# Expert down projection for the middle expert pairs: split-precision weights and activations, with a re-planned SBUF tag ring and a halved activation stage

A Trainium2 kernel in Tile, reviewed for correctness before it was run.

## The reference

~~~python
import jax, jax.numpy as jnp
from jax import lax
import numpy as np
D_MODEL = 1024
BATCH = 1
SEQ = 256
DEPTH = 1
CHUNK = 64
QBLOCK = 128
SB_HEADS = 8
SB_HEAD_DIM = 64
SB_WIDTH = SB_HEADS * SB_HEAD_DIM
HG_HEADS = 8
HG_KDIM = 64
HG_VDIM = 64
HG_WIDTH = HG_HEADS * HG_KDIM
HG_VWIDTH = HG_HEADS * HG_VDIM
N_BRANCHES = 2
N_GROUPS = 4
EXPERTS_PER_GROUP = 4
N_EXPERTS = N_GROUPS * EXPERTS_PER_GROUP
TOP_K_INNER = 2
D_EXPERT = 512
IN_COLS = 3 * SB_WIDTH + 2 * HG_WIDTH + 2 * HG_VWIDTH + N_BRANCHES * D_MODEL
EPS = 1e-6
kernel_name = 'hybrid_stickbreak_hgrn2_hmoe'
def rmsnorm(x, g):
    xf = x.astype(jnp.float32)
    var = jnp.mean(xf * xf, axis=-1, keepdims=True)
    return (xf * lax.rsqrt(var + EPS) * g.astype(jnp.float32)).astype(x.dtype)
def stick_breaking_attention(q, k, v):
    b, h, s, dh = q.shape
    nb = s // QBLOCK
    scale = dh ** -0.5
    key_pos = jnp.arange(s)
    q_blocks = q.reshape(b, h, nb, QBLOCK, dh).transpose(2, 0, 1, 3, 4)
    def one_block(args):
        q_blk, blk = args
        z = jnp.einsum('bhqd,bhkd->bhqk', q_blk, k, preferred_element_type=jnp.float32) * scale
        q_pos = blk * QBLOCK + jnp.arange(QBLOCK)
        mask = key_pos[None, :] < q_pos[:, None]
        log_beta = jax.nn.log_sigmoid(z)
        log_keep = jnp.where(mask, jax.nn.log_sigmoid(-z), 0.0)
        later = jnp.concatenate([log_keep[..., 1:], jnp.zeros_like(log_keep[..., :1])], axis=-1)
        log_survive = lax.cumsum(later, axis=3, reverse=True)
        a = jnp.where(mask, jnp.exp(log_beta + log_survive), 0.0)
        return jnp.einsum('bhqk,bhkd->bhqd', a.astype(v.dtype), v)
    out = lax.map(one_block, (q_blocks, jnp.arange(nb)))
    return out.transpose(1, 2, 0, 3, 4).reshape(b, h, s, dh)
def hgrn2_chunk_scan(q, k, log_f, v):
    b, s, h, dk = q.shape
    dv = v.shape[-1]
    nc = s // CHUNK
    def to_chunks(t):
        return t.reshape(b, nc, CHUNK, h, t.shape[-1]).transpose(1, 0, 3, 2, 4)
    causal = jnp.tril(jnp.ones((CHUNK, CHUNK), dtype=bool))
    def step(state, xs):
        qc, kc, gc, vc = xs
        cum = jnp.cumsum(gc, axis=2)
        diff = cum[:, :, :, None, :] - cum[:, :, None, :, :]
        decay = jnp.exp(jnp.where(causal[:, :, None], diff, -jnp.inf))
        scores = jnp.einsum('bhtk,bhsk,bhtsk->bhts', qc, kc, decay)
        o = (jnp.einsum('bhts,bhsv->bhtv', scores, vc)
             + jnp.einsum('bhtk,bhkv->bhtv', qc * jnp.exp(cum), state))
        last = cum[:, :, -1, :]
        state = (state * jnp.exp(last)[..., None]
                 + jnp.einsum('bhsk,bhsv->bhkv', kc * jnp.exp(last[:, :, None, :] - cum), vc))
        return state, o
    init = jnp.zeros((b, h, dk, dv), jnp.float32)
    _, out = lax.scan(step, init, (to_chunks(q), to_chunks(k), to_chunks(log_f), to_chunks(v)))
    return out.transpose(1, 0, 3, 2, 4).reshape(b, s, h, dv)
def mixer_sublayer(x, ln1_g, w_in, w_branch_sb, w_branch_hg, hg_norm_g, lb, w_out):
    f32 = jnp.float32
    bsz, s, _ = x.shape
    h = rmsnorm(x, ln1_g)
    proj = h @ w_in
    widths = [SB_WIDTH] * 3 + [HG_WIDTH] * 2 + [HG_VWIDTH] * 2 + [D_MODEL]
    splits = np.cumsum(widths).tolist()
    q_sb, k_sb, v_sb, q_hg, f_hg, i_hg, g_hg, gate_sb, gate_hg = jnp.split(proj, splits, axis=-1)
    def sb_heads(t):
        return t.reshape(bsz, s, SB_HEADS, SB_HEAD_DIM).transpose(0, 2, 1, 3)
    y_sb = stick_breaking_attention(sb_heads(q_sb), sb_heads(k_sb), sb_heads(v_sb))
    y_sb = y_sb.transpose(0, 2, 1, 3).reshape(bsz, s, SB_WIDTH)
    f = lb + (1.0 - lb) * jax.nn.sigmoid(f_hg.astype(f32))
    def hg_heads(t):
        return t.reshape(bsz, s, HG_HEADS, -1)
    o = hgrn2_chunk_scan(hg_heads(jax.nn.silu(q_hg.astype(f32))), hg_heads(1.0 - f),
                         hg_heads(jnp.log(f)), hg_heads(i_hg.astype(f32)))
    o = o * lax.rsqrt(jnp.mean(o * o, axis=-1, keepdims=True) + EPS)
    o = o.reshape(bsz, s, HG_VWIDTH) * hg_norm_g.astype(f32) * jax.nn.silu(g_hg.astype(f32))
    y_hg = o.astype(x.dtype)
    merged = (jax.nn.sigmoid(gate_sb) * (y_sb @ w_branch_sb)
              + jax.nn.sigmoid(gate_hg) * (y_hg @ w_branch_hg))
    return x + merged @ w_out
def hier_moe(h, w_rg, b_rg, w_re, b_re, w_gate, w_up, w_down):
    f32 = jnp.float32
    bsz, s, d = h.shape
    t = h.reshape(-1, d)
    n = t.shape[0]
    g_logits = (t @ w_rg).astype(f32) + b_rg.astype(f32)
    p_group = jax.nn.softmax(g_logits, axis=-1)
    g_idx = jnp.argmax(g_logits, axis=-1)
    w_grp = jnp.take_along_axis(p_group, g_idx[:, None], axis=1)
    e_logits = ((t @ w_re).astype(f32) + b_re.astype(f32)).reshape(n, N_GROUPS, EXPERTS_PER_GROUP)
    in_group = jnp.take_along_axis(e_logits, g_idx[:, None, None], axis=1)[:, 0]
    top_v, top_i = lax.top_k(in_group, TOP_K_INNER)
    w_sel = jax.nn.softmax(top_v, axis=-1) * w_grp
    expert_ids = g_idx[:, None] * EXPERTS_PER_GROUP + top_i
    combine = jnp.sum(jax.nn.one_hot(expert_ids, N_EXPERTS, dtype=f32) * w_sel[..., None], axis=1)
    y = jnp.zeros((n, d), f32)
    for e in range(N_EXPERTS):
        a = jax.nn.silu(t @ w_gate[e]) * (t @ w_up[e])
        y = y + combine[:, e:e + 1] * (a @ w_down[e]).astype(f32)
    return y.astype(h.dtype).reshape(bsz, s, d)
def setup_inputs(seed: int = 0) -> dict:
    key = jax.random.key(seed)
    ks = jax.random.split(key, 17)
    f32 = jnp.float32
    def nrm(k, shape, scale):
        return jax.random.normal(k, shape, f32) * scale
    return {
        'x': nrm(ks[0], (BATCH, SEQ, D_MODEL), 1.0),
        'ln1_g': 1.0 + nrm(ks[1], (DEPTH, D_MODEL), 0.02),
        'w_in': nrm(ks[2], (DEPTH, D_MODEL, IN_COLS), D_MODEL ** -0.5),
        'w_branch_sb': nrm(ks[3], (DEPTH, SB_WIDTH, D_MODEL), SB_WIDTH ** -0.5),
        'w_branch_hg': nrm(ks[4], (DEPTH, HG_VWIDTH, D_MODEL), HG_VWIDTH ** -0.5),
        'hg_norm_g': 1.0 + nrm(ks[5], (DEPTH, HG_VWIDTH), 0.02),
        'hg_lb_logits': nrm(ks[6], (DEPTH + 1, HG_WIDTH), 0.1),
        'w_out': nrm(ks[7], (DEPTH, D_MODEL, D_MODEL), D_MODEL ** -0.5),
        'ln2_g': 1.0 + nrm(ks[8], (DEPTH, D_MODEL), 0.02),
        'w_router_group': nrm(ks[9], (DEPTH, D_MODEL, N_GROUPS), D_MODEL ** -0.5),
        'b_router_group': nrm(ks[10], (DEPTH, N_GROUPS), 0.01),
        'w_router_expert': nrm(ks[11], (DEPTH, D_MODEL, N_EXPERTS), D_MODEL ** -0.5),
        'b_router_expert': nrm(ks[12], (DEPTH, N_EXPERTS), 0.01),
        'w_exp_gate': nrm(ks[13], (DEPTH, N_EXPERTS, D_MODEL, D_EXPERT), D_MODEL ** -0.5),
        'w_exp_up': nrm(ks[14], (DEPTH, N_EXPERTS, D_MODEL, D_EXPERT), D_MODEL ** -0.5),
        'w_exp_down': nrm(ks[15], (DEPTH, N_EXPERTS, D_EXPERT, D_MODEL), D_EXPERT ** -0.5),
        'final_g': 1.0 + nrm(ks[16], (D_MODEL,), 0.02),
    }
def reference(x, ln1_g, w_in, w_branch_sb, w_branch_hg, hg_norm_g, hg_lb_logits, w_out, ln2_g,
              w_router_group, b_router_group, w_router_expert, b_router_expert,
              w_exp_gate, w_exp_up, w_exp_down, final_g):
    lb_all = jnp.cumsum(jax.nn.softmax(hg_lb_logits.astype(jnp.float32), axis=0), axis=0)
    for l in range(DEPTH):
        x = mixer_sublayer(x, ln1_g[l], w_in[l], w_branch_sb[l], w_branch_hg[l], hg_norm_g[l],
                           lb_all[l], w_out[l])
        x = x + hier_moe(rmsnorm(x, ln2_g[l]), w_router_group[l], b_router_group[l],
                         w_router_expert[l], b_router_expert[l],
                         w_exp_gate[l], w_exp_up[l], w_exp_down[l])
    return rmsnorm(x, final_g)
_drawn_inputs = setup_inputs
def setup_inputs(seed=0):
    import zlib
    import numpy as np
    out = dict(_drawn_inputs(seed))
    spreads = {}
    factors = {'hg_norm_g': 5.07,
     'hg_lb_logits': 3.515,
     'ln2_g': 3.441,
     'b_router_group': 5.835,
     'b_router_expert': 6.584,
     'final_g': 2.864}
    for name, (base, spread) in spreads.items():
        noise = np.random.default_rng([zlib.crc32(name.encode()), seed]).standard_normal(out[name].shape)
        drawn = base * np.exp(spread * noise) if base else spread * noise
        out[name] = __import__('jax').numpy.asarray(drawn.astype(out[name].dtype))
    for name, factor in factors.items():
        out[name] = (out[name] * factor).astype(out[name].dtype)
    return out
~~~

## The kernel before

This version passed the check below.

Parts that the change does not touch are left out, as marked.

~~~python
import contextlib
from contextlib import ExitStack
import concourse.bass as bass
import concourse.tile as tile
from concourse import mybir
from concourse.masks import make_identity
from concourse._compat import with_exitstack
F32 = mybir.dt.float32
F32R = mybir.dt.float32r
BF16 = mybir.dt.bfloat16
I32 = mybir.dt.int32
AF = mybir.ActivationFunctionType
ALU = mybir.AluOpType
AX = mybir.AxisListType
PSUM = bass.MemoryType.PSUM
P = 128
NTOK = 256
D = 1024
KT = D // P
NE = 16
DE = 512
CAP = 64
EPS = 1e-6
THRESH = CAP
@with_exitstack
def hybrid_kernel(ctx: ExitStack, tc: tile.TileContext, x, ln1_g, w_in, w_bsb, w_bhg, hg_norm_g,
                  hg_lb, w_out, ln2_g, w_rg, b_rg, w_re, b_re, w_gate, w_up, w_down, final_g, out):
    nc = tc.nc
    cp = ctx.enter_context(tc.tile_pool(name="cp", bufs=1))
    bp = ctx.enter_context(tc.tile_pool(name="bp", bufs=1, reuse_waits="tile"))
    ps = ctx.enter_context(tc.tile_pool(name="ps", bufs=1, space=PSUM, reuse_waits="tile"))
# ... lines 32 to 38 left out
    def nosync(ins, after):
        tc.add_manual_dep(ins, after.name, mybir.DependencyInfo(
# ... lines 41 to 54 left out
    EXPLN, SIGM, SILU = "natural_log_exp_and_others", "sigmoid_and_others", "silu_and_others"
    ctx.enter_context(tc.manual_schedule(engines={mybir.EngineType.PE}))
    def blk(tag, shape, dt=F32, name=None):
        return bp.tile([P] + list(shape), dt, name=name or tag, tag=tag)
# ... lines 59 to 71 left out
    ident = cp.tile([P, P], F32, name="ident")
    make_identity(nc, ident)
    epst = cp.tile([P, 1], F32, name="epst")
    nc.vector.memset(epst, EPS)
    LV = [1, 2, 4, 8, 16, 32, 64]
# ... lines 77 to 79 left out
    tro = cp.tile([P, 2, P], F32R, name="tro")
# ... lines 81 to 106 left out
    iota1 = cp.tile([P, CAP], F32, name="iota1")
    nc.gpsimd.iota(iota1, [[1, CAP]], base=1, channel_multiplier=0,
                   allow_small_or_imprecise_dtypes=True)
    trib = cp.tile([P, P], BF16, name="trib")
    nc.gpsimd.memset(trib, 1.0)
    nc.gpsimd.affine_select(trib, trib, [[1, P]], ALU.is_gt, 0.0, base=0, channel_multiplier=-1)
    oneb = cp.tile([P, P], BF16, name="oneb")
    nc.vector.memset(oneb, 1.0)
    ltri = cp.tile([P, 4, 4], F32, name="ltri")
    nc.gpsimd.memset(ltri, 1.0)
    nc.gpsimd.affine_select(ltri, ltri, [[1, 4], [-1, 4]], ALU.is_gt, 0.0, base=0, channel_multiplier=0)
    def warm(n, tag):
        pw = ps.tile([P, P], F32, name="warm%d" % warm.n, tag=tag)
# ... lines 120 to 124 left out
    g1c = cp.tile([P, 8], F32, name="g1c")
    cols = cp.tile([P, 28], F32, name="cols")
    pcol = ps.tile([P, 32], F32, name="pcol", tag="D0")
# ... lines 128 to 130 left out
    def rms_scale(dst, ss, n, nm):
        v = cp.tile(list(ss.shape), F32, name="v_" + nm)
        y = cp.tile(list(ss.shape), F32, name="y_" + nm)
# ... lines 134 to 150 left out
    load.n = 0
    def split(raw, shape, k, pieces=1, pool=()):
        split.n += 1
        h = blk("sh%d" % (split.n % 2), shape, F32R, name="h%s" % k)
# ... lines 155 to 173 left out
    COLS = [8, 9, 6, 7, 12, 13, 0, 2, 1, 3]
    WIDE = [4, 10, 14, 16, 18, 20]
    NCH = len(COLS)
    NUN = NCH + 2 * len(WIDE)
# ... lines 178 to 190 left out
    ss1 = cp.tile([P, 2], F32, name="ss1")
# ... lines 192 to 199 left out
    pts = [ps.tile([P, 2, NTOK], F32, name="pt%d" % k2, tag=["B0", "B1", "C0", "C1"][k2]) for k2 in range(4)]
# ... lines 201 to 213 left out
    QZ = blk("m2", [4, 2, NTOK], name="QZ")
# ... lines 215 to 224 left out
    lb = cp.tile([P, 4], F32, name="lb")
    oml = cp.tile([P, 4], F32, name="oml")
    def vectors():
        pcol = ps.tile([P, 32], F32, name="pcol2", tag="D0")
# ... lines 229 to 232 left out
        lbm = cp.tile([P, 4], F32, name="lbm")
        nc.vector.tensor_max(lbm, cols[:, 0:4], cols[:, 4:8])
        lbe = cp.tile([P, 2, 4], F32, name="lbe")
# ... lines 236 to 244 left out
    def wide(n, t):
        g, kh = (n - NCH) // 2, (n - NCH) % 2
        wh, wl = chunks[n]
        if kh == 0:
            pps[g, t] = ps.tile([P, 512], F32, name="pv%d_%d" % (g, t), tag="A%d" % t)
# ... lines 250 to 257 left out
    def half(n, m):
        wh, wl = chunks[n]
        if m == 0:
            pps[n] = ps.tile([P, 2, 256], F32, name="pp%d" % n, tag="A%d" % (n % 2))
# ... lines 262 to 295 left out
    dg = cp.tile([P, 2, 8], F32, name="dg")
    E = {1: fE.rearrange("p a n -> p (a n)")}
    ebuf = m7[:, 1]
    def diag():
        pd = ps.tile([P, 2, 4, 2], F32, name="pd", tag="C0")
# ... lines 301 to 304 left out
        for t in range(2):
            nc.gpsimd.tensor_mul(at[:, t], ident[:, None, :].to_broadcast([P, 8, P]),
                                 dg[:, t, :, None].to_broadcast([P, 8, P]))
    def level(i):
        B = LV[i]
        n = 64 // B
        for t in range(2):
            pl = ps.tile([P, 4, 2, 64], F32, name="pl%d_%d" % (i, t), tag="C%d" % t)
# ... lines 313 to 334 left out
    def cross():
        for g in range(2):
            pl = ps.tile([P, 2, 2, P], F32, name="px%d" % g, tag="C%d" % g)
# ... lines 338 to 345 left out
    def hg_o(g):
        po = pos[g] = ps.tile([P, 2, NTOK], F32, name="po%d" % g, tag="C%d" % g)
# ... lines 348 to 356 left out
        s = slice(2 * g, 2 * g + 2)
        act(osb[:, 0, s], po, AF.Copy)
        nc.gpsimd.tensor_mul(osb[:, 1, s], osb[:, 0, s], osb[:, 0, s])
    def hg_m(g):
        s = slice(2 * g, 2 * g + 2)
        pm = ps.tile([P, 2, NTOK], F32, name="pm%d" % g, tag="B%d" % g)
        nc.tensor.matmul(pm, bones, osb[:, 1, s], start=True, stop=True)
        if not yhgs:
            yhgs.append([blk(tg, [4, NTOK], F32R, "yhg" + tg) for tg in ("yha", "yhb")])
        yhg = yhgs[0]
        rs, o = osb[:, 1, s], osb[:, 0, s]
        act(rs, pm, AF.Ln, bias=epst)
        act(rs, rs, AF.Exp, scale=-0.5)
        nt = blk("w%d" % g, [2, NTOK], name="nt%d" % g)
        act(nt, rs, AF.Square)
        nc.vector.scalar_tensor_tensor(nt, pm, EPS, nt, ALU.add, ALU.mult)
        nc.vector.scalar_tensor_tensor(rs, nt, -3.0, rs, ALU.add, ALU.mult)
        nc.gpsimd.tensor_mul(o, o, rs)
        nc.gpsimd.tensor_mul(o, o, sgt[:, s])
    def hg_y(g):
        s = slice(2 * g, 2 * g + 2)
        yhg, o = yhgs[0], osb[:, 0, s]
        act(yhg[0][:, s], o, AF.Copy)
        marks["dve"] = nc.vector.tensor_sub(yhg[1][:, s], o, yhg[0][:, s].bitcast(F32)).ins
    wks, us, zs = {}, {}, {}
    def sb_z(hp):
        wk = wks[hp] = blk("w%d" % (hp % 2), [2, 2, 384], name="sbw%d" % hp)
        us[hp] = [blk("yh" + "ab"[h], [2, 384], F32R, name="sbu%d%d" % (hp, h)) for h in range(2)]
        for h in range(2):
            zs[hp, h] = ps.tile([P, 384], F32, name="z%d_%d" % (hp, h), tag="B%d" % h)
# ... lines 387 to 391 left out
        for h in range(2):
            u, z = wk[:, h, 0], zs[hp, h]
            uh, ul = us[hp][h][:, 0], us[hp][h][:, 1]
            act(u, z, AF.Abs)
            act(u, u, AF.Exp, scale=-1.0)
            act(u, u, AF.Ln, bias=1.0)
            nc.vector.scalar_tensor_tensor(u, z, 0.0, u, ALU.max, ALU.add)
            for c0 in (0, 256):
                nc.gpsimd.affine_select(u[:, c0:c0 + P], u[:, c0:c0 + P], [[1, P]], ALU.is_gt, 0.0,
                                        base=0, channel_multiplier=-1)
            act(uh, u, AF.Copy)
            nc.vector.tensor_sub(ul, u, uh.bitcast(F32))
    def sb_t(hp):
# ... lines 405 to 417 left out
    def sb_av(hp):
        py = ps.tile([P, NTOK], F32, name="py%d" % hp, tag="D0")
        for kt, q0, c0, st in ((0, 0, 0, True), (1, P, 256, False)):
            for h in range(2):
                hd = 2 * hp + h
                nc.tensor.matmul(py[h * 64:h * 64 + 64, q0:256], vv[:, 0, kt, hd * 64:hd * 64 + 64],
                                 wks[hp][:, h, 1, c0:c0 + 256 - q0], start=st, stop=not st,
                                 skip_group_check=True)
        act(ysb[:, 0, hp], py, AF.Copy)
        nc.vector.tensor_sub(ysb[:, 1, hp], py, ysb[:, 0, hp].bitcast(F32))
    tasks = {(0, 0): [vectors], (4, 1): [diag], (5, 0): [lambda: level(0)], (6, 0): [lambda: level(1)], (7, 0): [lambda: level(2)],
# ... lines 429 to 437 left out
    for n in range(NUN):
        if n == 0:
            with tc.issue_after(marks["hT"]), tc.issue_after(marks["hL"]):
                pre(1)
        else:
            pre(n + 1)
        if n == 6:
# ... lines 445 to 451 left out
        for m in range(2):
            if n >= NCH:
                pp = wide(n, m)
                g, kh = (n - NCH) // 2, (n - NCH) % 2
                if kh == 0:
                    pass
                elif g < 2:
                    nc.vector.tensor_copy(vv[:, g, m], pp)
                else:
                    gt = gsb if g < 4 else ghg
                    act(gt[:, m, 512 * (g % 2):512 * (g % 2) + 512], pp, AF.Copy if n < SIG0 else AF.Sigmoid)
            else:
                pp = half(n, m)
            if m == 1 and n < NCH:
                i = n % 2
                if n == 0:
                    act_set(SIGM)
                if n < 2:
                    ev_f(i, pp)
                elif n < 4:
                    ev_q(i, pp)
                elif n < 6:
                    ev_g(i, pp)
                else:
                    sl = slice(2 * (n // 8), 2 * (n // 8) + 2)
                    if i == 0:
                        nc.vector.tensor_scalar_mul(qkT[:, 0, sl], pp, 0.125)
                    else:
                        act(qkT[:, 1, sl], pp, AF.Copy)
            for t in tasks.get((n, m), ()):
                with tc.issue_after(marks["split"]) if n > 16 else contextlib.nullcontext():
                    t()
    wr = cp.tile([P, KT, 20], F32, name="wr")
    br = cp.tile([P, 20], F32, name="br")
# ... lines 486 to 490 left out
    with tc.issue_after(marks["dve"]):
        nc.vector.tensor_tensor(wr, wr, g2c[:, :, None].to_broadcast([P, KT, 20]), ALU.mult)
    mH = blk("tH", [KT, NTOK], F32R, "mH")
    mL = blk("tL", [KT, NTOK], F32R, "mL")
# ... lines 495 to 497 left out
    V = nc.vector
    def pre2(n):
        if n < 4:
            raw = load(wbv[n // 2][:, :, (n % 2) * 512:(n % 2) * 512 + 512], [4, 512])
            post[n] = split(raw, [4, 512], "b%d" % n, pieces=2)
        elif n < 8:
            kh, c = divmod(n - 4, 2)
            if n == 4:
                state["tags"], state["n"] = ["m0", "m2", "m3", "m6"], 0
            raw = load(wov[:, 4 * kh:4 * kh + 4, c * 512:(c + 1) * 512], [4, 512])
            if n == 7:
                h = blk("ys", [4, 512], F32R, "ho3")
                l = [blk(tg, [2, 512], F32R, "lo3" + tg) for tg in ("yha", "yhb")]
                for i in range(2):
                    sl = slice(2 * i, 2 * i + 2)
                    act(h[:, sl], raw[:, sl], AF.Copy)
                    nc.gpsimd.tensor_sub(l[i], raw[:, sl], h[:, sl].bitcast(F32))
                post[n] = [h[:, k] for k in range(4)], [l[k // 2][:, k % 2] for k in range(4)]
            else:
                h, l = split(raw, [4, 512], "o%d" % (n - 4), pieces=2, pool=(1,) if n < 6 else ())
                post[n] = [h[:, k] for k in range(4)], [l[:, k] for k in range(4)]
    rtag = state["n"] + 4
    pre2(0)
    def project(n, t):
# ... lines 522 to 524 left out
        pb = ps.tile([P, 512], F32, name="pb%d_%d" % (n, t), tag="A%d" % t)
        sl = slice(t * P, t * P + P)
        for k in range(4):
            nc.tensor.matmul(pb, y[0][:, k, sl], wh[:, k], start=k == 0, stop=False)
            nc.tensor.matmul(pb, y[0][:, k, sl], wl[:, k], start=False, stop=False)
            nc.tensor.matmul(pb, y[1][:, k, sl], wh[:, k], start=False, stop=k == 3)
        return pb
    def merge(n, t, pb):
        b, c = divmod(n, 2)
# ... lines 534 to 539 left out
    def m_tr(c, t):
        for k in range(4):
            if t == 0 and k % 2 == 0:
                ptm[c, k // 2] = ps.tile([P, 2, NTOK], F32, name="ptm%d%d" % (c, k // 2), tag="BC"[c] + str(k // 2))
            nc.tensor.transpose(ptm[c, k // 2][:, k % 2, t * P:t * P + P],
                                ghg[:, t, (4 * c + k) * P:(4 * c + k) * P + P], ident)
    def m_split(c):
        for k2 in range(2):
            s = slice(4 * c + 2 * k2, 4 * c + 2 * k2 + 2)
            marks["mH"] = act(mH[:, s], ptm[c, k2], AF.Copy).ins
            marks["mL"] = V.tensor_sub(mL[:, s], ptm[c, k2], mH[:, s].bitcast(F32)).ins
    for n in range(4):
        if n < 3:
            pre2(n + 1)
        for t in range(2):
            pb = project(n, t)
            if n == 2 and t == 1:
                pre2(4)
            with tc.issue_after(marks["split"]) if n == 2 else contextlib.nullcontext():
                merge(n, t, pb)
            if n == 3 and t == 0:
                m_tr(0, 0)
                m_tr(0, 1)
                m_split(0)
    nc.gpsimd.tensor_copy(idr, ident)
    plg = ps.tile([P, 2, 32], F32, name="plg", tag="D0")
    ss2 = cp.tile([P, 2, 4], F32, name="ss2")
    xta = cp.tile([P, 2, P], F32, name="xta")
    xH = blk("gs", [2, D], F32R, "xH")
    xL = blk("gh", [2, D], F32R, "xL")
    def small(name, shape, dt=F32):
        return cp.tile([P] + shape, dt, name=name)
    def o_tr(c, t, tag="D1", dst=xta):
        ptr = ps.tile([P, 2, P], F32, name="ptr%d%d" % (c, t), tag=tag)
        for j in range(2):
            nc.tensor.transpose(ptr[:, j], x2[:, t, c * 256 + j * P:c * 256 + j * P + P], ident)
        with tc.high_priority():
            marks["tr"] = V.tensor_copy(dst, ptr).ins
    def o_lg(c, t, src=xta):
        for j in range(2):
            nc.tensor.matmul(plg[:, t, 0:20], src[:, j], wr[:, 2 * c + j],
                             start=(c == 0 and j == 0 and t == 0), stop=(c == 3 and j == 1),
                             skip_group_check=True)
    def o_add(t, c0, c1, pp):
        return V.tensor_add(x2[:, t, c0:c1], x2[:, t, c0:c1], pp).ins
    def o_sq(i, t, c0, c1):
        return act(xL[:, t, c0:c1], x2[:, t, c0:c1], AF.Square, accum_out=ss2[:, t, i:i + 1]).ins
    def rows4(xx, t, c0, c1):
        k = c0 // 512 * 512
        return xx[:, t, k:k + 512].rearrange("q (r p) -> q r p", r=4)[:, :, (c0 - k) // 4:(c1 - k) // 4]
    def chan4(t, c0, c1):
        return x2[:, t, c0:c1].rearrange("q (p r) -> q r p", r=4)
    def o_h(t, c0, c1):
        act(rows4(xH, t, c0, c1), chan4(t, c0, c1), AF.Copy)
    def o_l(t, c0, c1, eng=nc.gpsimd):
        eng.tensor_sub(rows4(xL, t, c0, c1), chan4(t, c0, c1), rows4(xH, t, c0, c1).bitcast(F32))
# ... lines 596 to 609 left out
    def onehot(q, t):
        return V.tensor_tensor(Sr[:, t * 256:t * 256 + 256].rearrange("p (e c) -> p e c", e=4),
                        iota1[:, None, :].to_broadcast([P, 4, CAP]),
                        posm[:, t, 4 * q:4 * q + 4, None].to_broadcast([P, 4, CAP]), ALU.is_equal).ins
    def rms_last(dst, ss, b, eng=None):
        eng = eng or V
        y, w = b[:, 2:3], b[:, 3:4]
        act(y, ss, AF.Ln, bias=b[:, 0:1], scale=1.0 / D)
        eng.tensor_scalar(w, ss, -0.5 / D, b[:, 1:2], ALU.mult, ALU.add)
        last = act(y, y, AF.Exp, scale=-0.5).ins
        eng.tensor_scalar(w, y, y, w, ALU.mult, ALU.mult)
        eng.tensor_scalar(dst, w, 1.5, y, ALU.add, ALU.mult)
        return last
    def rms_first(b, ss):
        V.tensor_scalar(b[:, 0:1], ss, 1.0 / D, EPS, ALU.mult, ALU.add)
        V.tensor_scalar_mul(b[:, 1:2], b[:, 0:1], -0.5)
    def rms_second(b, ss):
        i = V.tensor_scalar(b[:, 0:1], ss, 1.0 / D, b[:, 0:1], ALU.mult, ALU.add).ins
        return i, V.tensor_scalar_mul(b[:, 1:2], b[:, 0:1], -0.5).ins
    def route_rms(t, i, ss):
        rms_last(sc[:, t:t + 1], ss, sb3[:, t])
    def route_pre(t):
        rms_first(sb3[:, t], ss2[:, t, 0:1])
    def route_rank(t):
        l5, c, e = lg[:, t], cgt[:, t], ceq[:, t]
        with tc.issue_after(marks["tr"]):
            V.scalar_tensor_tensor(l5.rearrange("p g e -> p (g e)"), plg[:, t, 0:20], sc[:, t:t + 1], br,
                                   ALU.mult, ALU.add)
        li = l5[:, :, :, None].to_broadcast([P, 5, 4, 4])
        lj = l5[:, :, None, :].to_broadcast([P, 5, 4, 4])
        V.tensor_tensor(e, lj, li, ALU.is_equal)
        V.tensor_tensor(c, lj, li, ALU.is_gt)
        V.tensor_tensor(e, e, ltri[:, None].to_broadcast([P, 5, 4, 4]), ALU.mult)
        V.tensor_add(c, c, e)
        V.tensor_reduce(rank[:, t], c, AX.X, ALU.add)
        V.tensor_single_scalar(og[:, t], rank[:, t, 0], 0.0, ALU.is_equal)
        V.scalar_tensor_tensor(sel[:, t], rank[:, t, 1:5], 1.5, og[:, t, :, None].to_broadcast([P, 4, 4]),
                               ALU.is_lt, ALU.mult)
    def route_pos(t):
        if t == 0:
            prks.append(ps.tile([P, 3, NE], F32, name="prk", tag="C1"))
        prk = prks[0]
        if t == 0:
            nc.tensor.matmul(prk[:, 0], trib, self_[:, 0], start=True, stop=True)
        else:
            nc.tensor.matmul(prk[:, 1], oneb, self_[:, 0], start=True, stop=False)
            nc.tensor.matmul(prk[:, 1], trib, self_[:, 1], start=False, stop=True)
        marks["pos%d" % t] = V.scalar_tensor_tensor(posm[:, t], prk[:, t], 1.0, self_[:, t],
                                                    ALU.add, ALU.mult).ins
    def gather0(t, ks=range(KT)):
        for k in ks:
            for i, xx in enumerate((xH, xL)):
                nc.tensor.matmul(pgs[k // 2][:, k % 2], xx[:, t, k * P:k * P + P],
                                 Sr[:, t * 256:t * 256 + 256],
                                 start=(t == 0 and i == 0 and k % 2 == 0), stop=(t == 1 and i == 1),
                                 skip_group_check=True)
    act_set(EXPLN)
    pq = {}
    def o_mm(n, t, ks=range(4)):
        kh, c = divmod(n - 4, 2)
        wh, wl = post[n]
        if kh == 0 and ks[0] == 0:
            pq[c, t] = ps.tile([P, 512], F32, name="pq%d%d" % (c, t), tag="AB"[c] + str(t))
        sl = slice(t * P, t * P + P)
        for k in ks:
            a, b = mH[:, 4 * kh + k, sl], mL[:, 4 * kh + k, sl]
            nc.tensor.matmul(pq[c, t], a, wh[k], start=kh == k == 0, stop=False)
            nc.tensor.matmul(pq[c, t], a, wl[k], start=False, stop=False)
            nc.tensor.matmul(pq[c, t], b, wh[k], start=False, stop=kh == 1 and k == 3)
    with tc.issue_after(marks["mH"]), tc.issue_after(marks["mL"]):
        pre2(5)
# ... lines 681 to 696 left out
    route_rms(0, 1, ss2[:, 0, 1:2])
    todo = {(6, 0): [(o_tr, 0, 0)], (6, 1): [(o_lg, 0, 0), (o_tr, 1, 0)], (6, 2): [(o_lg, 1, 0), (o_tr, 2, 0)],
            (6, 3): [(o_lg, 2, 0), (o_tr, 3, 0)], (7, 0): [(o_lg, 3, 0)],
            (7, 1): [(o_tr, 0, 1), (route_rank, 0)], (7, 2): [(o_lg, 0, 1), (o_tr, 1, 1)], (7, 3): [(o_lg, 1, 1), (route_pos, 0)]}
    for n in (6, 7):
        for k in range(4):
            o_mm(n, 1, range(k, k + 1))
            for f, *a in todo[n, k]:
                f(*a)
        if n == 6:
            o_ev(0, 1, 0, 512, pq[0, 1])
            route_pre(1)
    mr = blk("yha", [4, 256], F32R, name="mr")
    mf = blk("yhb", [4, 256], name="mf")
    Sr = mr[:, 2:4].rearrange("p a b -> p (a b)")
    Sq = Sr.bitcast(F32)
    late = [mf[:, 2 + i].rearrange("p (a b) -> p a b", b=P) for i in range(2)]
    pgs = [ps.tile([P, 2, 256], F32, name="pg0_%d" % k2, tag=["A0", "C0", "B0", "A1"][k2]) for k2 in range(4)]
    PYT = ["B1", "D1", "D0", "C1"]
    py = {}
    def residual(i):
        t, dh = divmod(i, 2)
        py[i] = ps.tile([P, 512], F32, name="py_%d" % i, tag=PYT[i])
        for j, xx in enumerate((xH, xL)):
            nc.tensor.matmul(py[i], idr,
                             xx[:, t, 512 * dh:512 * dh + 512].rearrange("q (r p) -> q p r", r=4),
                             start=j == 0, stop=False, skip_group_check=True)
    def queue(*ins):
# ... lines 725 to 736 left out
    queue(add0, add1, marks["pos0"], oh, b0, b1, tr0, tr1)
    gather0(0, range(0, 4))
    with tc.issue_after(last_sq), tc.issue_after(tr1):
        root = rms_last(sc[:, 1:2], ss2[:, 1, 2:3], sb3[:, 1])
    with tc.issue_after(root):
        o_h(1, 512, 768)
        o_h(1, 768, 1024)
    o_lg(2, 1, late[0])
    o_lg(3, 1, late[1])
    gather0(0, range(4, KT))
    route_rank(1)
    residual(0)
    residual(1)
    route_pos(1)
    with tc.issue_after(onehot(0, 1)):
        o_l(1, 512, 768, V)
        o_l(1, 768, 1024, V)
    gather0(1)
    mx, ex = small("mx", [2, 5, 1]), small("ex", [2, 5, 4])
    l10 = lg.rearrange("p t g e -> p (t g) e")
    V.tensor_reduce(mx.rearrange("p t g e -> p (t g) e"), l10, AX.X, ALU.max)
    V.tensor_tensor(ex, lg, mx.to_broadcast([P, 2, 5, 4]), ALU.subtract)
    act(ex, ex, AF.Exp)
    den = small("den", [2, 2])
    comb = small("comb", [2, NE])
    V.tensor_tensor(comb, ex[:, :, 1:5].rearrange("p t g e -> p t (g e)"), self_, ALU.mult)
    V.tensor_reduce(den[:, :, 0], ex[:, :, 0], AX.X, ALU.add)
    V.tensor_reduce(den[:, :, 1], comb, AX.X, ALU.add)
    V.tensor_mul(den[:, :, 0], den[:, :, 0], den[:, :, 1])
    V.reciprocal(den[:, :, 0], den[:, :, 0])
    V.tensor_tensor(comb, comb, den[:, :, 0:1].to_broadcast([P, 2, NE]), ALU.mult)
    cmax = small("cmax", [1])
    cmaxi = small("cmaxi", [1], I32)
    prk = prks[0]
    nc.tensor.matmul(prk[:, 2], oneb, self_[:, 0], start=True, stop=False)
    nc.tensor.matmul(prk[:, 2], oneb, self_[:, 1], start=False, stop=True)
    V.tensor_reduce(cmax, prk[:, 2], AX.X, ALU.max)
    V.tensor_copy(cmaxi, cmax)
    act_set(SILU)
    state["tags"] = (["w0", "w1", "m4", "m7", "m1", "m5", "cst"]
                     + ["r%d" % ((rtag + i) % 3) for i in range(3)]
                     + ["m0", "m6", "m2", "m3", "sh0", "sl0", "sh1", "sl1", "tH", "tL"])
    state["n"] = 0
    NP = NE // 2
    wts = {}
    def load_gu(p):
        for nm, w in (("g", w_gate), ("u", w_up)):
            if p == NP - 1 and nm == "u":
                load_gain()
            for kh in range(2):
                for j in range(2):
                    wts[nm, p, j, kh] = load(
                        w[2 * p + j].rearrange("(k p r) f -> p k r f", p=P, r=4)[:, kh], [4, DE],
                        tag="x" if (nm, p, j, kh) == ("u", 0, 1, 1) else None)
    def load_d(p):
        src = [w_down[2 * p + j].rearrange("(k p r) d -> p k r d", p=P, r=2) for j in range(2)]
        if p < NP - 1:
            for fh in range(2):
                for j in range(2):
                    wts["d", p, j, fh] = load(src[j][:, fh], [2, D])
            return
        for dh in range(2):
            for j in range(2):
                wts["d", p, j, dh] = load(None, [2, 2, 512], parts=2)
            if dh == 0:
                pieces = ((0, 1, 0, 512), (1, 2, 0, 512))
            else:
                pieces = ((0, 2, 0, 256), (0, 1, 256, 512), (1, 2, 256, 512))
            for f0, f1, c0, c1 in pieces:
                for j in range(2):
                    for f in range(f0, f1):
                        nc.sync.dma_start(wts["d", p, j, dh][:, f, :, c0:c1],
                                          src[j][:, f, :, 512 * dh + c0:512 * dh + c1])
    STa = mr[:, 0:2]
    aT_ = mf[:, 0:2].rearrange("p a (b c) -> p (a b) c", c=P)
    abuf = mf[:, 2:4].rearrange("p a b -> p (a b)")
    cwall = small("cwall", [NP, 2])
    caug = small("caug", [2, NP, 3])
    V.tensor_copy(caug[:, :, :, 0:2], comb.rearrange("p t (q e) -> p t q e", e=2))
    V.tensor_copy(caug[:, :, :, 2], sc[:, :, None].to_broadcast([P, 2, NP]))
    xgs = {}
    def wtile():
        wtile.n += 1
        return ("C0", "B0")[wtile.n % 2]
    wtile.n = 0
    def gather(q):
        xg = xgs[q] = blk("ys", [KT, 256], name="xg%d" % q)
        if q:
            onehot(q, 0)
            onehot(q, 1)
        for k2 in range(KT // 2):
            pg = pgs[k2] if q == 0 else ps.tile([P, 2, 256], F32, name="pg%d_%d" % (q, k2), tag=wtile())
            for j in range(2 if q else 0):
                k = 2 * k2 + j
                i = 0
                for t in range(2):
                    for xx in (xH, xL):
                        nc.tensor.matmul(pg[:, j], xx[:, t, k * P:k * P + P],
                                         Sr[:, t * 256:t * 256 + 256], start=i == 0, stop=i == 3)
                        i += 1
            ks = slice(2 * k2, 2 * k2 + 2)
            if k2 % 2:
                V.tensor_tensor(xg[:, ks], pg,
                                g2p[:, k2 // 2, k2 % 2 * 2:k2 % 2 * 2 + 2, None].to_broadcast([P, 2, 256]), ALU.mult)
            else:
                for j in range(2):
                    k = 2 * k2 + j
                    act(xg[:, k], pg[:, j], AF.Copy, scale=g2p[:, k // 4, k % 4:k % 4 + 1])
    def prep(p):
        pw = ps.tile([P, 512], F32, name="pw%d" % p, tag=wtile())
        sv = [Sq[:, t * 256 + (p % 2) * P:t * 256 + (p % 2) * P + P] for t in range(2)]
        for t in range(2):
            nc.tensor.matmul(pw[:, 256:259], sv[t], caug[:, t, p], start=t == 0, stop=t == 1)
        for t in range(2):
            nc.tensor.transpose(pw[:, t * P:t * P + P], sv[t], ident)
        for j in range(2):
            V.tensor_copy(cwall[j * 64:j * 64 + 64, p, 0:1], pw[j * 64:j * 64 + 64, 256 + j:257 + j])
        V.tensor_copy(cwall[:, p, 1:2], pw[:, 258:259])
        act(STa[:, p % 2], pw[:, 0:256], AF.Copy)
    def gateup(p, nm):
        pt = ps.tile([P, DE], F32, name="p%s%d" % (nm, p), tag="A0" if nm == "g" else "A1")
        xg = xgs[p // 2][:, :, (p % 2) * P:(p % 2) * P + P]
        for k in range(KT):
            for j in range(2):
                nc.tensor.matmul(pt[j * 64:j * 64 + 64], xg[:, k, j * 64:j * 64 + 64],
                                 wts[nm, p, j, k // 4][:, k % 4], start=k == 0, stop=k == KT - 1)
        return pt
    def mid(p, pgt, put):
        act(abuf, pgt, AF.Silu, scale=cwall[:, p, 1:2])
        V.scalar_tensor_tensor(abuf, put, cwall[:, p, 1:2], abuf, ALU.mult, ALU.mult)
        pT = ps.tile([P, 4, P], F32, name="pT%d" % p, tag=wtile())
        for f in range(4):
            nc.tensor.transpose(pT[:, f], abuf[:, f // 2 * 256 + f % 2:f // 2 * 256 + 256:2], ident)
        V.tensor_copy(aT_, pT)
    def down(p, c0, c1, between=None):
        pd = ps.tile([P, c1 - c0], F32, name="pd%d_%d" % (p, c0), tag=wtile())
        dh, o = c0 // 512, c0 // 512 * 512
        for f in range(4):
            if f == 2 and between:
                between()
            for j in range(2):
                nc.tensor.matmul(pd[j * 64:j * 64 + 64], aT_[:, f, j * 64:j * 64 + 64],
                                 wts["d", p, j, dh][:, f // 2, f % 2, c0 - o:c1 - o], start=f == 0, stop=f == 3)
        return pd
    def down_rows(p):
        pds = [ps.tile([P, 512], F32, name="pd%d_%d" % (p, c), tag=wtile()) for c in range(2)]
        for f in range(4):
            for c in range(2):
                for j in range(2):
                    nc.tensor.matmul(pds[c][j * 64:j * 64 + 64], aT_[:, f, j * 64:j * 64 + 64],
                                     wts["d", p, j, f // 2][:, f % 2, 512 * c:512 * c + 512],
                                     start=f == 0, stop=f == 3)
        return pds
    def weigh(p, pd, yh, c0, c1):
        act(yh[:, 0, c0:c1], pd, AF.Copy, scale=cwall[:, p, 0:1])
        V.scalar_tensor_tensor(yh[:, 1, c0:c1], pd, cwall[:, p, 0:1], yh[:, 0, c0:c1].bitcast(F32),
                               ALU.mult, ALU.subtract)
    def total(t, c0, c1):
        return py[2 * t + c0 // 512][:, c0 % 512:c0 % 512 + c1 - c0]
    def scatter(p, yh, c0, c1):
        for t in range(2):
            for hl in range(2):
                nc.tensor.matmul(total(t, c0, c1), STa[:, p % 2, t * P:t * P + P], yh[:, hl, c0:c1],
                                 start=False, stop=False, skip_group_check=True)
    gf = {}
    def load_gain():
        gf["g"] = blk("tL", [2, D], name="gfin")
        nc.sync.dma_start(gf["g"][:, 0], final_g.unsqueeze(0).to_broadcast([P, D]))
    gather(0)
    yprev = None
    for p in range(NP):
        load_gu(p)
        load_d(p)
        pgt = gateup(p, "g")
        if p == 0:
            prep(0)
        put = gateup(p, "u")
        if p:
            scatter(p - 1, yprev, 0, 512)
            scatter(p - 1, yprev, 512, 1024)
        else:
            residual(2)
            residual(3)
        mid(p, pgt, put)
        if p == NP - 2:
            over = nc.values_load(cmaxi[0:1, 0:1], min_val=0, max_val=NTOK)
        if p + 1 < NP:
            if p % 2:
                gather((p + 1) // 2)
            prep(p + 1)
        yprev = blk("x", [2, D], F32R, name="yh%d" % p)
        if p < NP - 1:
            for c, pd in enumerate(down_rows(p)):
                weigh(p, pd, yprev, 512 * c, 512 * c + 512)
    ov = out.rearrange("(t p) d -> p t d", p=P)
    sq = blk("w0", [2, D], name="sq")
    junk = blk("sl1", [2, D], name="junk")
    ss3 = small("ss3", [2, 2])
    rs3 = small("rs3", [2])
    rb3 = small("rb3", [2, 4])
    def fin_part(t, dh, src):
        ds = slice(dh * 512, dh * 512 + 512)
        y = src(t, dh * 512, dh * 512 + 512)
        act(junk[:, t, ds], y, AF.Square, accum_out=ss3[:, t, dh:dh + 1])
        if dh == 0:
            V.tensor_mul(sq[:, t, ds], y, gf["g"][:, 0, ds])
            rms_first(rb3[:, t], ss3[:, t, 0:1])
    def fin_rms(t):
        return rms_last(rs3[:, t:t + 1], ss3[:, t, 1:2], rb3[:, t], nc.gpsimd if t else V)
    def fin_out(t, src):
        r = rs3[:, t:t + 1]
        if t == 0:
            V.tensor_scalar_mul(sq[:, t, 0:512], sq[:, t, 0:512], r)
        else:
            act(sq[:, t, 0:512], sq[:, t, 0:512], AF.Copy, scale=r)
        nc.sync.dma_start(ov[:, t, 0:512], sq[:, t, 0:512])
        V.scalar_tensor_tensor(sq[:, t, 512:], src(t, 512, 1024), r, gf["g"][:, 0, 512:], ALU.mult, ALU.mult)
        nc.sync.dma_start(ov[:, t, 512:], sq[:, t, 512:])
    def fin(src):
# ... lines 956 to 967 left out
    for t in range(2):
        fin_part(t, 0, total)
    pd = down(p, 768, 1024, lambda: scatter(p, yprev, 512, 768))
    ylast = blk("sl0", [256], name="ylast")
    act(ylast, pd, AF.Copy, scale=cwall[:, p, 0:1])
    for t in range(2):
        nc.tensor.matmul(total(t, 768, 1024), STa[:, lp, t * P:t * P + P].bitcast(F32), ylast,
                         start=False, stop=True, skip_group_check=True)
    fin(total)
    with tc.If(over > THRESH):
# ... lines 978 to 988 left out
        for k in range(KT):
            pt = ps.tile([P, NTOK], F32, name="dpt%d" % k, tag="A%d" % (k % 2))
            for t in range(2):
                nc.tensor.transpose(pt[:, t * P:t * P + P], xd[:, t, k * P:k * P + P], ident)
            V.tensor_scalar_mul(tT[:, k], pt, g2c[:, k:k + 1])
        yd = blk("sl0", [2, D], name="yd")
        V.tensor_copy(yd, xs)
        state["tags"], state["n"] = ring + ["m5", "m6", "m7", "cst"], 0
        for e in range(NE):
            wd = {}
# ... lines 999 to 1002 left out
            for nm in "gu":
                for t in range(2):
                    pgu[nm, t] = ps.tile([P, DE], F32, name="d%s%d%d" % (nm, e, t),
                                         tag=("A" if nm == "g" else "B") + str(t))
            for nm in "gu":
                for kh in range(2):
                    for t in range(2):
                        for k in range(4):
                            nc.tensor.matmul(pgu[nm, t], tT[:, 4 * kh + k, t * P:t * P + P], wd[nm, kh][:, k],
                                             start=kh == 0 and k == 0, stop=kh == 1 and k == 3)
            ad = blk("m3", [2, DE], name="ad%d" % e)
            adT = blk("m4", [4, NTOK], name="adT%d" % e)
            for t in range(2):
                act(ad[:, t], pgu["g", t], AF.Silu)
                V.tensor_mul(ad[:, t], ad[:, t], pgu["u", t])
                pT = ps.tile([P, 4, P], F32, name="dT%d%d" % (e, t), tag="C%d" % t)
                for f in range(4):
                    nc.tensor.transpose(pT[:, f], ad[:, t, f * P:f * P + P], ident)
                V.tensor_copy(adT[:, :, t * P:t * P + P], pT)
            for dh in range(2):
                ds = slice(512 * dh, 512 * dh + 512)
                wdn = load(w_down[e].rearrange("(k p) d -> p k d", p=P)[:, :, ds], [4, 512])
                for t in range(2):
                    pd = ps.tile([P, 512], F32, name="dd%d%d%d" % (e, dh, t), tag="D%d" % t)
                    for f in range(4):
                        nc.tensor.matmul(pd, adT[:, f, t * P:t * P + P], wdn[:, f], start=f == 0, stop=f == 3)
                    V.scalar_tensor_tensor(yd[:, t, ds], pd, comb[:, t, e:e + 1], yd[:, t, ds], ALU.mult, ALU.add)
        def whole(t, c0, c1):
            return yd[:, t, c0:c1]
        for t in range(2):
            fin_part(t, 0, whole)
        fin(whole)
_INS = ['x', 'ln1_g', 'w_in', 'w_branch_sb', 'w_branch_hg', 'hg_norm_g', 'hg_lb_logits', 'w_out', 'ln2_g',
        'w_router_group', 'b_router_group', 'w_router_expert', 'b_router_expert',
        'w_exp_gate', 'w_exp_up', 'w_exp_down', 'final_g']
_OUTS = [((1, 256, 1024), 'float32')]
def kernel(**inputs):
# ... lines 1040 to 1046 left out
    for name in _INS:
        a = _np.ascontiguousarray(inputs[name])
        arrays[f"in_{name}_dram"] = a
        args.append(nc.dram_tensor(f"in_{name}_dram", a.shape, _mybir.dt.from_np(a.dtype), kind="ExternalInput").ap())
    for i, (shape, dtype) in enumerate(_OUTS):
        dt = _mybir.dt.from_np(_np.dtype(dtype))
        args.append(nc.dram_tensor(f"out_{i}_dram", shape, dt, kind="ExternalOutput").ap())
    with _tile.TileContext(nc) as tc:
        hybrid_kernel(tc, *args)
    r = _run(nc, [arrays], core_ids=[0])
    got = tuple(r.results[0][f"out_{i}_dram"] for i in range(len(_OUTS)))
    return got[0]
~~~

## The change

For expert pairs 2 to 5, the down projection is moved from full FP32 matmuls to three FP32R matmuls: high×high, high×low and low×high. Each raw down-weight tile is split into a rounded high part and a residual by ScalarE and VectorE, and the transposed activations are split the same way on the way out of PSUM. Four ring tags are set aside for the high parts and one spare tag rotates for the low parts, each freed raw slot becoming the next spare. The SiLU/up stage is also cut into two 256-column halves so that transposes can begin earlier.

~~~diff
--- before.py
+++ after.py
@@ -778,9 +778,16 @@
                      + ["m0", "m6", "m2", "m3", "sh0", "sl0", "sh1", "sl1", "tH", "tL"])
     state["n"] = 0
     NP = NE // 2
     wts = {}
+    SPL = range(2, 6)
+    ring = state["tags"]
+    room = {}
     def load_gu(p):
+        if p == SPL[0]:
+            order = [ring[(state["n"] + i) % 20] for i in range(20)]
+            room["h"], room["l"] = order[16:], order[15]
+            state["tags"], state["n"] = order[:15], 0
         for nm, w in (("g", w_gate), ("u", w_up)):
             if p == NP - 1 and nm == "u":
                 load_gain()
             for kh in range(2):
@@ -793,8 +800,9 @@
         if p < NP - 1:
             for fh in range(2):
                 for j in range(2):
                     wts["d", p, j, fh] = load(src[j][:, fh], [2, D])
+                    room[p, j, fh] = (state["n"] - 1) % len(state["tags"])
             return
         for dh in range(2):
             for j in range(2):
                 wts["d", p, j, dh] = load(None, [2, 2, 512], parts=2)
@@ -806,11 +814,29 @@
                 for j in range(2):
                     for f in range(f0, f1):
                         nc.sync.dma_start(wts["d", p, j, dh][:, f, :, c0:c1],
                                           src[j][:, f, :, 512 * dh + c0:512 * dh + c1])
+    wdh = {}
+    def split_d(p):
+        for fh in range(2):
+            for j in range(2):
+                raw, n = wts["d", p, j, fh], room[p, j, fh]
+                h = blk(room["h"][2 * fh + j], [2, D], F32R, name="dh%d_%d%d" % (p, j, fh))
+                low = blk(room["l"], [2, D], F32R, name="dl%d_%d%d" % (p, j, fh))
+                for i in range(2):
+                    act(h[:, i], raw[:, i], AF.Copy)
+                    V.tensor_sub(low[:, i], raw[:, i], h[:, i].bitcast(F32))
+                wdh[p, j, fh] = h, low
+                state["tags"][n], room["l"] = room["l"], state["tags"][n]
     STa = mr[:, 0:2]
-    aT_ = mf[:, 0:2].rearrange("p a (b c) -> p (a b) c", c=P)
-    abuf = mf[:, 2:4].rearrange("p a b -> p (a b)")
+    mids = {"a": [mf[:, 2], mf[:, 3]], "T": mf[:, 0:2].rearrange("p a (b c) -> p (a b) c", c=P)}
+    def mid_room(p):
+        if p == SPL[0]:
+            mids["a"] = [cp.tile([P, 256], F32, name="ab" + tg, tag=tg) for tg in ("xta", "tro")]
+            aT = blk("yhb", [2, 4, P], F32R, name="aTr")
+            mids["H"], mids["L"] = aT[:, 0], aT[:, 1]
+        elif p == SPL[-1] + 1:
+            mids["T"] = blk("yhb", [4, P], name="aTf")
     cwall = small("cwall", [NP, 2])
     caug = small("caug", [2, NP, 3])
     V.tensor_copy(caug[:, :, :, 0:2], comb.rearrange("p t (q e) -> p t q e", e=2))
     V.tensor_copy(caug[:, :, :, 2], sc[:, :, None].to_broadcast([P, 2, NP]))
@@ -861,30 +887,48 @@
                 nc.tensor.matmul(pt[j * 64:j * 64 + 64], xg[:, k, j * 64:j * 64 + 64],
                                  wts[nm, p, j, k // 4][:, k % 4], start=k == 0, stop=k == KT - 1)
         return pt
     def mid(p, pgt, put):
-        act(abuf, pgt, AF.Silu, scale=cwall[:, p, 1:2])
-        V.scalar_tensor_tensor(abuf, put, cwall[:, p, 1:2], abuf, ALU.mult, ALU.mult)
+        mid_room(p)
+        ab = mids["a"]
+        for i in range(2):
+            act(ab[i], pgt[:, i * 256:i * 256 + 256], AF.Silu, scale=cwall[:, p, 1:2])
         pT = ps.tile([P, 4, P], F32, name="pT%d" % p, tag=wtile())
-        for f in range(4):
-            nc.tensor.transpose(pT[:, f], abuf[:, f // 2 * 256 + f % 2:f // 2 * 256 + 256:2], ident)
-        V.tensor_copy(aT_, pT)
+        for i in range(2):
+            V.scalar_tensor_tensor(ab[i], put[:, i * 256:i * 256 + 256], cwall[:, p, 1:2], ab[i], ALU.mult, ALU.mult)
+            for f in range(2):
+                nc.tensor.transpose(pT[:, 2 * i + f], ab[i][:, f::2], ident)
+        if p in SPL:
+            for f in (0, 2):
+                act(mids["H"][:, f:f + 2], pT[:, f:f + 2], AF.Copy)
+                V.tensor_sub(mids["L"][:, f:f + 2], pT[:, f:f + 2], mids["H"][:, f:f + 2].bitcast(F32))
+        else:
+            V.tensor_copy(mids["T"], pT)
     def down(p, c0, c1, between=None):
         pd = ps.tile([P, c1 - c0], F32, name="pd%d_%d" % (p, c0), tag=wtile())
         dh, o = c0 // 512, c0 // 512 * 512
         for f in range(4):
             if f == 2 and between:
                 between()
             for j in range(2):
-                nc.tensor.matmul(pd[j * 64:j * 64 + 64], aT_[:, f, j * 64:j * 64 + 64],
+                nc.tensor.matmul(pd[j * 64:j * 64 + 64], mids["T"][:, f, j * 64:j * 64 + 64],
                                  wts["d", p, j, dh][:, f // 2, f % 2, c0 - o:c1 - o], start=f == 0, stop=f == 3)
         return pd
     def down_rows(p):
         pds = [ps.tile([P, 512], F32, name="pd%d_%d" % (p, c), tag=wtile()) for c in range(2)]
+        if p in SPL:
+            todo = [(a, w, f, c) for f2 in (0, 2) for aw in ((("H", 0), ("H", 1)), (("L", 0),))
+                    for f in (f2, f2 + 1) for c in range(2) for a, w in aw]
+            for n, (a, w, f, c) in enumerate(todo):
+                for j in range(2):
+                    nc.tensor.matmul(pds[c][j * 64:j * 64 + 64], mids[a][:, f, j * 64:j * 64 + 64],
+                                     wdh[p, j, f // 2][w][:, f % 2, 512 * c:512 * c + 512],
+                                     start=n in (0, 2), stop=f == 3 and a == "L")
+            return pds
         for f in range(4):
             for c in range(2):
                 for j in range(2):
-                    nc.tensor.matmul(pds[c][j * 64:j * 64 + 64], aT_[:, f, j * 64:j * 64 + 64],
+                    nc.tensor.matmul(pds[c][j * 64:j * 64 + 64], mids["T"][:, f, j * 64:j * 64 + 64],
                                      wts["d", p, j, f // 2][:, f % 2, 512 * c:512 * c + 512],
                                      start=f == 0, stop=f == 3)
         return pds
     def weigh(p, pd, yh, c0, c1):
@@ -906,8 +950,10 @@
     yprev = None
     for p in range(NP):
         load_gu(p)
         load_d(p)
+        if p in SPL:
+            split_d(p)
         pgt = gateup(p, "g")
         if p == 0:
             prep(0)
         put = gateup(p, "u")
~~~

## The check

The check is the build for the chip, then a run in the instruction-level simulator with its race detector on. The run must end, and the outputs must be finite and agree with the reference within bounds. The ways it can end:

A. it passes
B. a data race: two accesses to the same memory (SBUF, PSUM or DRAM) that nothing orders, a PSUM bank conflict among them
C. a semaphore race: a wait that different increments can meet, or an increment or clear that is not ordered with a wait and can change what the wait sees
D. deadlock or hang: instructions wait on each other for ever, whether the build finds the cycle, the simulator stops, or the run times out
E. NaN or inf turns up in an output or on the way
F. wrong values: finite, but they differ from the reference by more than the check allows
G. a read of memory that was never written or still holds another tile's data, or an access out of bounds
H. the build refuses the kernel: no space, an operand or instruction that the hardware rules do not allow, or a check of the builder such as low-precision accumulation
I. the chip stops the program with an error

## The review, before the run

**FP32R at output partition 64.** This place deserves the least trust. The new loop writes `pds[c][j * 64:j * 64 + 64]` with F32R operands, so j=1 starts at partition 64. Every visible F32R matmul in the old version (`project`, `o_mm`, `residual`, `gather0`, `gather`, `scatter`) fills all 128 output partitions. The visible 64-partition outputs (`sb_av`, `gateup`, the old `down` and `down_rows`) use FP32 operands. The Trainium skill, "PSUM — Partial Sum Buffer", mentions that float32r matmuls force the full column-group mask. If the build ties that mask to output partition 0, it refuses the kernel. No shown line proves the combination legal or illegal.

**Accumulation flags.** `todo` begins f=0: c=0 (H0, H1), then c=1 (H0, H1). Hence `start=n in (0, 2)` is the first matmul of each bank. `stop=f == 3 and a == "L"` is the last of each bank. The two j halves lie in different quadrants, and the skill page measures the clear per written quadrant, so neither start wipes the other half. Each bank and half gets 4×3 matmuls.

**Ring arithmetic.** There are 20 tags. If the explicit `tag="x"` load does not advance the counter, n is 23 when pair 2 begins.
- `order[16:]` is then tL, w0, w1, m4, which held pair 1's four down tiles.
- `order[15]` is tH, pair 1's last up tile.
- All of these are last read in trip 1, before `split_d(2)`.
- If the counter does advance, everything shifts by one and the roles stay the same.

With 15 tags, the down indices are 8–11, 5–8, 2–5 and 14,0,1,2 for pairs 2 to 5. `room[p, j, fh]` records `(state["n"] - 1) % 15` right after each load, so the index matches.

**Spare rotation.** `state["tags"][n], room["l"] = room["l"], state["tags"][n]` evaluates its right side first. The low tile's tag enters the ring, and the dead raw tag becomes the next spare. Each tag sees raw, next low, later load in code order. A later load waits for `down_rows` of an earlier trip, and nothing earlier waits on it. No slot cycle was found.

**Tail tags.** Following the swaps, pair 7 loads gate into sl1, m7, m1, m5 and down into m0, m6, m2, m3. `gfin` (tL), `sq` (w0), `junk` (sl1) and `ylast` (sl0) fall on tiles already consumed by then.

**The name `ring`.** The fallback uses `ring + ["m5", "m6", "m7", "cst"]`. The change binds `ring` in the same function. If the fallback assigns its own `ring` in the omitted lines, nothing changes. If it relied on an earlier binding, it would load into w0 while `sq` is still needed, which is a slot deadlock at build. The visible text leaves a small risk.

**yhb, xta, tro.** `mf` is last used by `down_rows(1)`. `aTr` is 2×4×128×4 = 4 KiB, equal to `mf`. `aTf` replaces it at pair 6, after `down_rows(5)`. The new `ab` tiles are 1 KiB, the size of `xta` and `tro`, whose visible uses are over.

**PSUM sharing in `mid`.** All four transposes precede the reads of `pT` in code order. The bank tracker orders the PE writes against the ScalarE and VectorE reads, as it already did for `ptm`.

**Indices.** `ab[i][:, f::2]` equals the old `f // 2 * 256 + f % 2` stride-2 slice. The pairing of `f // 2` and `f % 2` with the weight tiles is unchanged.

**Uninitialised reads.** Both halves `i` of h and low are written, and both `f` pairs of H and L.

**Numerics.** Only low×low is dropped, the same scheme as `project` and `o_mm`. FP32R tiles are produced by writes of that dtype. `Copy` already runs beside SiLU in this phase.

Slots, order, flags and arithmetic close. FP32R column placement and the reused name stay open without a line that condemns either.

Chances: A 0.53, B 0.03, C 0.01, D 0.10, E 0.01, F 0.05, G 0.03, H 0.23, I 0.01

Forecast: A

## The result

The version deadlocked.

~~~text
DeadlockException: Deadlock detected!
Tile wt127_3501 (needed by I-3502, InstDMACopy from kernel.py::149) is waiting for a slot of tag 'w0' of pool 'bp' (bufs=1); all of that tag's slots are held by sq_3380.
Tile wt142_3687 (needed by I-3688, InstDMACopy from kernel.py::149) is waiting for a slot of tag 'sl0' of pool 'bp' (bufs=1); all of that tag's slots are held by yd_3499.
Tile wt143_3743 (needed by I-3744, InstDMACopy from kernel.py::149) is waiting for a slot of tag 'sh1' of pool 'bp' (bufs=1); all of that tag's slots are held by tT_3466.
Tile wt144_3757 (needed by I-3758, InstDMACopy from kernel.py::149) is waiting for a slot of tag 'sl1' of pool 'bp' (bufs=1); all of that tag's slots are held by junk_3381.
Tile wt146_3773 (needed by I-3774, InstDMACopy from kernel.py::149) is waiting for a slot of tag 'tL' of pool 'bp' (bufs=1); all of that tag's slots are held by gfin_3301.
Tile wt147_3775 (needed by I-3776, InstDMACopy from kernel.py::149) is waiting for a slot of tag 'm5' of pool 'bp' (bufs=1); all of that tag's slots are held by wt132_3577.
Tile wt148_3777 (needed by I-3778, InstDMACopy from kernel.py::149) is waiting for a slot of tag 'm6' of pool 'bp' (bufs=1); all of that tag's slots are held by wt138_3667.
Tile wt149_3833 (needed by I-3834, InstDMACopy from kernel.py::149) is waiting for a slot of tag 'm7' of pool 'bp' (bufs=1); all of that tag's slots are held by wt130_3507.
Tile wt150_3847 (needed by I-3848, InstDMACopy from kernel.py::149) is waiting for a slot of tag 'cst' of pool 'bp' (bufs=1); all of that tag's slots are held by wt133_3591.
Tile wt152_3863 (needed by I-3864, InstDMACopy from kernel.py::149) is waiting for a slot of tag 'w1' of pool 'bp' (bufs=1); all of that tag's slots are held by wt128_3503.
Tile wt155_3923 (needed by I-3924, InstDMACopy from kernel.py::149) is waiting for a slot of tag 'm1' of pool 'bp' (bufs=1); all of that tag's slots are held by wt131_3563.
Tile wt158_3953 (needed by I-3954, InstDMACopy from kernel.py::149) is waiting for a slot of tag 'r2' of pool 'bp' (bufs=1); all of that tag's slots are held by wt134_3593.
Tile wt159_3955 (needed by I-3956, InstDMACopy from kernel.py::149) is waiting for a slot of tag 'r0' of pool 'bp' (bufs=1); all of that tag's slots are held by wt135_3595.
Tile wt160_3957 (needed by I-3958, InstDMACopy from kernel.py::149) is waiting for a slot of tag 'r1' of poo
  line 1100, in kernel: with _tile.TileContext(nc) as tc:
~~~

## Why

**The fault.** The change binds a new name in the body of `hybrid_kernel`: `ring = state["tags"]`. At that point `state["tags"]` is the twenty-tag expert ring that begins `["w0", "w1", "m4", "m7", "m1", "m5", "cst"]`. The fallback under `tc.If(over > THRESH)` already reads that name, in code the change does not touch: `state["tags"], state["n"] = ring + ["m5", "m6", "m7", "cst"], 0`. No shown line binds it in the old version, so it was bound in a left-out line. The fallback therefore now cycles over 24 entries, the twenty new ones plus four duplicates.

**The tile numbers prove this.** `yd_3499` is followed by one instruction, `V.tensor_copy(yd, xs)`, and then by `wt127_3501`. So wt127 is the first load of the fallback's expert loop, at index 0, tag `w0`.
- wt128 holds `w1` (index 1), wt130 `m7` (3), wt131 `m1` (4), wt132 `m5` (5), wt133 `cst` (6), wt138 `m6` (11).
- wt142 wants `sl0` (15), wt143 `sh1` (16), wt144 `sl1` (17), wt146 `tL` (19).
- wt147 to wt150 want `m5`, `m6`, `m7`, `cst` (20 to 23).
- wt152 wants `w1` again, one lap of 24 after wt128.

Every entry the message shows agrees with the new list, unpermuted. The swaps in `split_d` act on the slice `order[:15]`, not on `ring`.

**The cycle.** In code order the holder comes first: `sq = blk("w0", [2, D], name="sq")`, written by `fin_part` before the `If`. The waiter is wt127, inside the `If`. The last accesses of `sq` come later still, in the fallback's `fin_part(t, 0, whole)` and `fin(whole)`. Those read `yd`, which the expert loop builds from the loaded weights, wt127 among them. So wt127 waits for `sq` to be released, and that release waits for work that needs wt127. With `bufs=1` there is no other slot.

**Other cycles of the same kind.** `yd` in `sl0`, `tT` in `sh1`, `junk` in `sl1` and `gfin` in `tL` each outlive the loads that ask for their tags. `tT` is read by every expert's gate and up matmuls. Dropping only `w0` from the list would leave these. The waits for `m5`, `m6`, `m7`, `cst`, `w1`, `m1`, `r2` and `r0` are on earlier weight tiles stuck behind the first stall.

**Repair.** No repair is shown. The smallest is a fresh name: `slots = state["tags"]` beside `SPL`, and `order = [slots[(state["n"] + i) % 20] for i in range(20)]` in `load_gu` (not run). If no left-out line uses the name `slots`, the fallback then gets its old list back. This removes the cause, because the long-lived tiles named above sit under the same tags as in the version that passed.

**Not involved.** The H/L matmul loop, `split_d`'s exchange of raw and spare tags, `mid_room` and the halved SiLU stage play no part in the message as printed, whose end is cut off.

**Not settled.** The contents and line of the old binding are not shown. The build stopped on leaving the `TileContext`, so this run does not settle the values, races, or the FP32R output at partition 64. Whether the renamed version passes is not run.

## On a chip

Nothing reaches the chip: the scheduler raises the exception while the kernel is built, whichever way the `If` would go at run time. The conflict is not only formal, since by the code a weight load placed over `tT` or `yd` would destroy data the fallback's later experts still need. This rests on the tool message and the code, and no chip run is shown.

## The review in hindsight

The review named the cause and chose another letter. Its paragraph on the name `ring` says the fallback "would load into w0 while `sq` is still needed, which is a slot deadlock at build", which is the first wait the message lists. It then gave D 0.10 with "The visible text leaves a small risk" and closed with "Slots, order, flags and arithmetic close".

The step that went wrong is the weighing. The review set out both cases, a binding inside the fallback and an earlier one, and the binding itself is not shown, so that much was open. Visible code did show that reading the new list would be a fault: the fallback appends `["m5", "m6", "m7", "cst"]` to `ring`, and the new list already holds all four, so the new `ring` was very likely not the list the fallback was written for.

The check under "Tail tags" stopped at the end of the main path, where it found the earlier tiles under the tags of `gfin`, `sq`, `junk` and `ylast` consumed "by then". It did not carry `sq`, `junk` and `gfin` on into the `If`, where `fin_part(t, 0, whole)` and `fin(whole)` use them again. Laying the twenty tags over the fallback's loads would have shown collisions at `w0`, `sl0`, `sl1` and `tL`, the first of them at the very first load; the tag of `tT` is in a left-out line. The larger share given to H rested on FP32R column placement, which this run did not settle.

## What to carry to other kernels

When a change binds a new name in a long kernel function, search the untouched code for readers of that name, nested functions defined above included, and especially rarely taken branches, which the build schedules all the same. When a list of slot tags changes, lay it over every later load that cycles through it and compare each tag with the tiles still to be accessed. A tile first written before a branch and used again at its end holds its slot through the whole branch, so with `bufs=1` a load in between that asks for the same tag, and whose data that end depends on, closes a cycle.
